# A change to a kernel

A Trainium2 kernel in Tile for eight cores. Each change is traced through the code before it is run; then its result is given, and at the end why.

## The inputs

From the reference program:

~~~python
D_MODEL = 1024
BATCH = 1
SEQ = 256
DEPTH = 2
N_HEADS = 8
HEAD_DIM = 64
V_HEAD_DIM = 2 * HEAD_DIM
ATTN_QK_W = N_HEADS * 2 * HEAD_DIM
ATTN_V_W = N_HEADS * V_HEAD_DIM
Q_BLOCK = 128
CONV_W = 1024
CONV_K = 3
NUM_BUCKETS = 32
MAX_DISTANCE = 128
FF_DENSE = 2816
N_EXPERTS = 8
TOP_K = 2
FF_EXPERT = 3584
RMS_EPS = 1e-6
IN_W = 2 * ATTN_QK_W + ATTN_V_W + 3 * CONV_W + 2 * D_MODEL
N_DENSE_LAYERS = (DEPTH + 1) // 2
N_MOE_LAYERS = DEPTH // 2
kernel_name = "hybrid_diffattn_shortconv_moe_trunk"
_drawn_inputs = setup_float32
def setup_float32(seed: int = 0) -> dict:
    key = jax.random.key(0)
    ks = jax.random.split(key, 17)
    f32 = jnp.float32
    nrm = lambda k, shape, s: (jax.random.normal(k, shape, f32) * s)
    x = jax.random.normal(ks[0], (BATCH, SEQ, D_MODEL), f32)
    rel_bias = nrm(ks[1], (NUM_BUCKETS, N_HEADS), 0.5)
    mix_norm_g = 1.0 + nrm(ks[2], (DEPTH, D_MODEL), 0.02)
    w_in = nrm(ks[3], (DEPTH, D_MODEL, IN_W), D_MODEL ** -0.5)
    lam_qk = nrm(ks[4], (DEPTH, 4, HEAD_DIM), 0.1)
    subln_g = 1.0 + nrm(ks[5], (DEPTH, V_HEAD_DIM), 0.02)
    conv_w = nrm(ks[6], (DEPTH, CONV_K, CONV_W), CONV_K ** -0.5)
    w_o_attn = nrm(ks[7], (DEPTH, ATTN_V_W, D_MODEL), ATTN_V_W ** -0.5)
    w_o_conv = nrm(ks[8], (DEPTH, CONV_W, D_MODEL), CONV_W ** -0.5)
    w_o = nrm(ks[9], (DEPTH, D_MODEL, D_MODEL), D_MODEL ** -0.5)
    ffn_norm_g = 1.0 + nrm(ks[10], (DEPTH, D_MODEL), 0.02)
    dense_w_gate_up = nrm(ks[11], (N_DENSE_LAYERS, D_MODEL, 2 * FF_DENSE), D_MODEL ** -0.5)
    dense_w_down = nrm(ks[12], (N_DENSE_LAYERS, FF_DENSE, D_MODEL), FF_DENSE ** -0.5)
    router_w = nrm(ks[13], (N_MOE_LAYERS, D_MODEL, N_EXPERTS), D_MODEL ** -0.5)
    expert_w_gate_up = nrm(ks[14], (N_MOE_LAYERS, N_EXPERTS, D_MODEL, 2 * FF_EXPERT), D_MODEL ** -0.5)
    expert_w_down = nrm(ks[15], (N_MOE_LAYERS, N_EXPERTS, FF_EXPERT, D_MODEL), FF_EXPERT ** -0.5)
    final_norm_g = 1.0 + nrm(ks[16], (D_MODEL,), 0.02)
    return {"x": x, "rel_bias": rel_bias, "mix_norm_g": mix_norm_g, "w_in": w_in,
            "lam_qk": lam_qk, "subln_g": subln_g, "conv_w": conv_w,
            "w_o_attn": w_o_attn, "w_o_conv": w_o_conv, "w_o": w_o,
            "ffn_norm_g": ffn_norm_g, "dense_w_gate_up": dense_w_gate_up,
            "dense_w_down": dense_w_down, "router_w": router_w,
            "expert_w_gate_up": expert_w_gate_up, "expert_w_down": expert_w_down,
            "final_norm_g": final_norm_g}
def setup_float32(seed=0):
    import zlib
    import numpy as np
    out = dict(_drawn_inputs(seed))
    spreads = {}
    factors = {}
    for name, (base, spread) in spreads.items():
        noise = np.random.default_rng([zlib.crc32(name.encode()), seed]).standard_normal(out[name].shape)
        drawn = base * np.exp(spread * noise) if base else spread * noise
        out[name] = __import__('jax').numpy.asarray(drawn.astype(out[name].dtype))
    for name, factor in factors.items():
        out[name] = (out[name] * factor).astype(out[name].dtype)
    return out
def setup_inputs():
    return {k: jnp.asarray(v).astype(jnp.bfloat16) for k, v in setup_float32(0).items()}
~~~

## The kernel

This version passes the check below. Parts that the changes do not touch are left out, as marked.

~~~python
import math
import numpy as np
import ml_dtypes
import concourse.bass as bass
import concourse.tile as tile
from concourse import mybir
BF = mybir.dt.bfloat16
F32 = mybir.dt.float32
H = mybir.dt.float16
I32 = mybir.dt.int32
U32 = mybir.dt.uint32
ALU = mybir.AluOpType
ACT = mybir.ActivationFunctionType
AX = mybir.AxisListType
CORES = ("core_a", "core_b", "hbm")
GROUPS = [list(range(8))]
EPS = 1e-6
FFD = 352
NCH = 14
CAP = 96
OUTSTANDING = 3
NRING = 48
# ... lines 23 to 35 left out
def _bucket(d):
    me = 16
    if d < me:
        return d
    v = np.log(np.float32(d) / np.float32(me)) / np.float32(math.log(128 / me)) * np.float32(32 - me)
    return min(me + int(np.int32(v)), 31)
def _consts():
    oh = np.zeros((33, 384), np.float32)
    for j in range(384):
        d = 255 - j
        if d >= 0:
            oh[_bucket(d), j] = 8.0
        else:
            oh[32, j] = -1e30
    return oh.astype(ml_dtypes.bfloat16)
def kernel(tc, ins, outs):
    nc = tc.nc
    out = outs[0]
    V, S, P, T = nc.vector, nc.scalar, nc.gpsimd, nc.tensor
# ... lines 55 to 59 left out
    with es:
# ... lines 61 to 63 left out
        wk = es.enter_context(tc.sbuf_pool(name="wk", bufs=1))
        acc = es.enter_context(tc.psum_pool(name="acc", bufs=4))
        aux = es.enter_context(tc.psum_pool(name="aux", bufs=3))
        dum = es.enter_context(tc.psum_pool(name="dum", bufs=1))
        dp = es.enter_context(tc.tile_pool(name="dp", bufs=1, space=bass.MemoryType.DRAM))
        hist = []
        queue = []
        def sync_dep(a, b, why):
            tc.add_manual_dep(a.ins, b.ins.name, mybir.DependencyInfo(
                mybir.DependencyClass.Sync, mybir.DependencyReason.DATA), reason=why)
        def bulk(o, i, depth=None, gate=None):
            ins_ = nc.sync.dma_start(o, i)
            depth = depth or (5 if len(hist) < 18 else OUTSTANDING)
            if len(hist) >= depth:
                sync_dep(ins_, hist[-depth], "bounded load queue")
            if gate is not None:
                sync_dep(ins_, gate, "loads after the exchange")
            hist.append(ins_)
            return ins_
        def pull(n, gate=None, depth=3):
            for _ in range(min(n, len(queue))):
                queue.pop(0)(depth, gate)
                gate = None
                if n > 4:
                    depth = 5
        def pk(ap):
            return ap.rearrange("(p k) c -> p k c", k=8)
        def rsq(o, i, scale):
            S.activation(o, i, ACT.Ln, scale=scale, bias=epst[:i.shape[0]])
            S.activation(o, o, ACT.Exp, scale=-0.5)
        def wtile():
            return ring.tile([128, 1024], BF, name="wt", tag="wt")
        def pin():
            last = {}
            for i in list(nc.cur_bb.bb.instructions):
                if getattr(i, 'engine', None) not in (mybir.EngineType.PE, mybir.EngineType.DVE, mybir.EngineType.Activation, mybir.EngineType.SP):
                    continue
                p = last.get(i.engine)
                if p is not None:
                    tc.add_manual_dep(i, p.name, mybir.DependencyInfo(
                        mybir.DependencyClass.NoSync, mybir.DependencyReason.DATA), reason="program order")
                last[i.engine] = i
        wsrc = cp.tile([128, 512], H, name="wsrc")
        V.memset(wsrc[:], 0.5)
        epst = cp.tile([128, 1], F32, name="epst")
        V.memset(epst[:], EPS)
        wps = dum.tile([128, 512], F32, name="wps")
        def warm(n):
            for _ in range(n):
                T.matmul(wps[:], lhsT=wsrc[:, 0:128], rhs=wsrc[:], start=True, stop=True)
        warm(4)
        xt = cp.tile([128, 2, 1024], BF, name="xt")
        xsrc = ins["x"][0].rearrange("(h p) d -> p h d", p=128)
        gsm = cp.tile([128, 4, 8], BF, name="gsm")
        cst = cp.tile([128, 384], H, name="cst")
        pid_v = V.partition_id()
        iof = cp.tile([128, 137], F32, name="iof")
        identf = cp.tile([128, 128], F32, name="identf")
# ... lines 122 to 126 left out
        identb = cp.tile([128, 128], BF, name="identb")
        nc.sync.dma_start(identb[:], idb[:, :])
        nc.sync.dma_start(gsm[:, 0, :], ins["mix_norm_g"][0].rearrange("(p k) -> p k", k=8))
        ident, ones, utri = cst[:, 0:128], cst[:, 128:256], cst[:, 256:384]
        S.preload_act_table_set("natural_log_exp_and_others")
        rb = cp.tile([33, 1], BF, name="rb")
        V.memset(rb[:], 1.0)
        S.dma_start(rb[0:32, :], ins["rel_bias"][:, :])
        oh = cp.tile([33, 384], BF, name="oh")
        S.dma_start(oh[:], ohd[:, :])
        onesf = cp.tile([128, 128], F32, name="onesf")
        V.memset(onesf[:], 1.0)
        lqb = cp.tile([1, 2, 4, 64], BF, name="lqb")
        sm8 = cp.tile([8, 128], BF, name="sm8")
        w_in = {}
        def load_win(l):
            src = pk(ins["w_in"][l])
            for k in range(8):
                def one(depth=None, gate=None, k=k):
                    t = wtile()
                    bulk(t[:], src[:, k, :], depth, gate)
                    w_in[l, k] = t
# ... lines 149 to 159 left out
                else:
                    queue.append(one)
        wo = {}
        def load_wo(l):
            for nm in ("w_o_conv", "w_o_attn", "w_o"):
                def one(depth=None, gate=None, nm=nm):
                    t = wtile()
                    t3 = t[:].rearrange("p (k c) -> p k c", k=8)
                    bulk(t3, pk(ins[nm][l]), depth, gate)
                    wo[nm, l] = t3
                queue.append(one)
        load_win(0)
        pid_sp = nc.sync.partition_id()
        gsrc = pk(ins["dense_w_gate_up"][0]).rearrange("p k (t c) -> p k t c", t=2)
        wgu = []
        for k in range(8):
            t = wtile()
            t3 = t[:, 0:2 * FFD].rearrange("p (t c) -> p t c", t=2)
            bulk(t3, gsrc[:, k, :, bass.ds(pid_sp * FFD, FFD)])
            wgu.append(t3)
        xr = cp.tile([128, 2, 128], BF, name="xr")
        load_wo(0)
        wdn = []
        dsrc = ins["dense_w_down"][0]
        for j in range(3):
            def one(depth=None, gate=None, j=j, n=min(128, FFD - 128 * j)):
                t = wtile()
                bulk(t[:n, :], dsrc[128 * j:128 * j + n, :], depth, gate)
                wdn.append(t)
            queue.append(one)
        gfr = cp.tile([1, 128], BF, name="gfr")
        nc.sync.dma_start(gfr[:], ins["final_norm_g"][:].unsqueeze(0))
        wrt = cp.tile([128, 8, 8], BF, name="wrt")
# ... lines 193 to 198 left out
        def load_gu(lst, off, c, hf, depth=None, gate=None):
            t = wtile()
            t3 = t[:].rearrange("p (k c) -> p k c", k=4)
            bulk(t3, egu[:, 4 * hf:4 * hf + 4, off + 256 * c:off + 256 * c + 256], depth, gate)
            lst[c][hf] = t3
        def load_dn(lst, c, hf, depth=None, gate=None):
            t = wtile()
            bulk(t[:], edn[c][:, hf, :], depth, gate)
            lst[c][hf] = t
        def queue_gu(c, wg, wu):
            for hf in range(2):
                for lst, off in ((wg, 0), (wu, 3584)):
                    queue.append(lambda depth=None, gate=None, a=(lst, off, c, hf): load_gu(*a, depth, gate))
        def queue_dn(c, wd):
            for hf in range(2):
                queue.append(lambda depth=None, gate=None, a=(wd, c, hf): load_dn(*a, depth, gate))
        for c in range(NCH + 2):
            if c < NCH:
# ... lines 217 to 220 left out
        rbb = cp.tile([33, 128], BF, name="rbb")
        bps = aux.tile([128, 512], F32, name="bps", tag="aux")
        brow = cp.tile([128, 384], BF, name="brow")
        bdr = dp.tile([128, 384], BF, name="bdr")
        bias = cp.tile([128, 256], BF, name="bias")
        skew = bdr[:, :].flatten()[127:127 + 128 * 383].rearrange("(p c) -> p c", c=383)[:, 0:256]
        g32 = cp.tile([128, 4, 8], F32, name="g32")
        V.tensor_copy(g32[:, 0, :], gsm[:, 0, :])
        xT, xss = [], []
        def x_in(h):
            ps = aux.tile([128, 8, 128], BF, name="xtp", tag="aux")
# ... lines 232 to 234 left out
            t = wk.tile([128, 8, 128], H, name=f"xa{h}", tag=f"xa{h}")
            V.tensor_tensor(t[:, 0:4, :], ps[:, 0:4, :],
                            g32[:, 0, 0:4].unsqueeze(2).to_broadcast([128, 4, 128]), ALU.mult)
            xT.append(t)
            ss = wk.tile([128, 1], F32, name=f"xss{h}")
            jk = wk.tile([128, 1024], H, name="xsq", tag="sq0")
            S.activation(jk[:], xt[:, h, :], ACT.Square, accum_out=ss[:])
            xss.append(ss)
            for k in range(4, 8):
                S.activation(t[:, k, :], ps[:, k, :], ACT.Copy, scale=g32[:, 0, k:k + 1])
# ... lines 245 to 247 left out
        def rb_(name, shape):
            return cp.tile(shape, H, name=name)
# ... lines 250 to 252 left out
        mr = [rb_(f"mr{h}", [128, 8, 128]) for h in range(2)]
        pr = [rb_(f"pr{h}", [128, 8, 128]) for h in range(2)]
        fr = [cp.tile([128, 8, 66], F32, name=f"fr{h}") for h in range(2)]
        tinyr = cp.tile([128, 8, 1], F32, name="tinyr")
        x1r = [[rb_(f"x1r{i}{h}", [128, 8, 128]) for h in range(2)] for i in range(2)]
        yr = x1r[1][0]
        shared = [t[:] for t in (*zr, *cr, *ar, *mr, *pr, *fr, tinyr, *x1r[0], *x1r[1])]
        NSEM = 30
        cc = es.enter_context(tc.collective(replica_groups=GROUPS, shared_outs=shared, sems=NSEM))
        semi = [0]
        def xchg(dst, src, pat, a2a=False, **kw):
            s = cc.sems[semi[0]]
            semi[0] += 1
            if a2a:
                inc = cc.remote_dma_broadcast_einops(dst, src, remote_sem=s, rearrange=pat, **kw)
            else:
                inc = cc.remote_dma_broadcast_einops(dst, src, remote_sem=s, repeat=pat, **kw)
            cc.wait_inc(s, inc, acquire=[dst])
        A2A = "R p S f -> S p R f"
        REMAP = "R (a b) f -> S (R a) b f"
        def sig(o, e):
            S.activation(e, e, ACT.Ln, bias=1.0)
            S.activation(o, e, ACT.Exp, scale=-1.0)
        def sq_of(xa, h):
            sq = wk.tile([128, 8, 128], H, name="sq", tag=f"sq{h}")
            V.tensor_tensor(sq[:], xa[:], xa[:], ALU.mult)
            V.tensor_tensor(sq[:, 0:4, :], sq[:, 0:4, :], sq[:, 4:8, :], ALU.add)
            return sq
        def rs_of(sq, h):
            ps = aux.tile([128, 128], F32, name="ssp", tag="aux")
            for k in range(4):
                T.matmul(ps[:], lhsT=ones, rhs=sq[:, k, :], start=(k == 0), stop=(k == 3))
            r = wk.tile([128, 128], F32, name="rs", tag=f"rs{h}")
            rsq(r[:], ps[:], 1.0 / 1024)
            return r
        qz = []
        for h in range(2):
            t = cp.tile([128, 2, 128], H, name=f"qz{h}")
            P.memset(t[:], 0.0)
            qz.append(t)
        def z_mm(pss, l, xa, h, k, m, first):
            T.matmul(pss[m // 4][:, m % 4, :], lhsT=w_in[l, k][:, m * 128:(m + 1) * 128], rhs=xa[h][:, k, :],
                     start=first, stop=(k == 7), skip_group_check=True)
        def z_out(pss, r, h, n=0):
            zs = wk.tile([128, 8, 128], H, name=f"zs{h}", tag=f"zs{h}")
            for i in range(2):
                g = V.tensor_tensor(zs[:, 4 * i:4 * i + 4, :], pss[i][:], r[:].unsqueeze(1).to_broadcast([128, 4, 128]), ALU.mult)
            xchg(zr[h][:], zs[:], A2A, a2a=True)
            pull(n, g)
        st = {}
        def conv(l, h, E):
            conv_a(l, h, E)
            conv_b(l, h, E)
        def conv_a(l, h, E):
            z = zr[h]
            u = wk.tile([128, 130], F32, name=f"u{h}", tag=f"u{h}")
            if h == 0:
                E.memset(u[:, 0:2], 0.0)
            else:
                E.tensor_copy(u[:, 0:2], st["u0"][:, 128:130])
            E.tensor_tensor(u[:, 2:130], z[:, 3, :], z[:, 5, :], ALU.mult)
            st[f"u{h}"] = u
            y = wk.tile([128, 128], F32, name=f"cy{h}", tag=f"cy{h}")
            st["cy", h] = y
            E.tensor_scalar(y[:], u[:, 2:130], smf[:, 3 * l + 2:3 * l + 3], None, ALU.mult)
        def conv_b(l, h, E):
            z, u, y = zr[h], st[f"u{h}"], st["cy", h]
            for t in (1, 0):
                wt = smf[:, 3 * l + t:3 * l + t + 1]
                if E is V:
                    V.scalar_tensor_tensor(y[:], u[:, t:t + 128], wt, y[:], ALU.mult, ALU.add)
                else:
                    y1 = wk.tile([128, 128], F32, name=f"cz{h}", tag=f"cz{h}{t}")
                    E.tensor_scalar(y1[:], u[:, t:t + 128], wt, None, ALU.mult)
                    E.tensor_tensor(y[:], y[:], y1[:], ALU.add)
            cs = wk.tile([128, 128], H, name=f"cs{h}", tag=f"cs{h}")
            g = E.tensor_tensor(cs[:], y[:], z[:, 4, :], ALU.mult)
            xchg(cr[h][:], cs[:], REMAP, sizes={"b": 8})
            pull(((0, 2), (0, 0))[l][h], g)
        def gates(h):
            g = wk.tile([128, 2, 128], F32, name=f"tg{h}", tag=f"tg{h}")
            S.activation(g[:], zr[h][:, 6:8, :], ACT.Exp, scale=-1.0)
            sig(g[:], g[:])
            st[f"tg{h}"] = g
        def vt(h):
            ps = aux.tile([128, 128], H, name="vps", tag="aux")
            T.transpose(ps[:], zr[h][:, 2, :], ident)
            v = wk.tile([128, 128], H, name=f"v{h}", tag=f"v{h}")
            S.activation(v[:], ps[:], ACT.Copy)
            st[f"v{h}"] = v
        def at1q(l, h):
            for m in range(2):
                V.tensor_copy(qz[h][64 * m:64 * m + 64, m, :], zr[h][64 * m:64 * m + 64, 0, :])
        def at1(l, h):
            nk = 128 * (h + 1)
            sp = acc.tile([128, 2, 256], F32, name="sp", tag="acc")
            for m in range(2):
                T.matmul(sp[:, m, :nk], lhsT=ident, rhs=bias[:, 256 - nk:256], start=(m == 0), stop=False, skip_group_check=True)
            for m in range(2):
                for kb in range(h + 1):
                    T.matmul(sp[:, m, kb * 128:(kb + 1) * 128], lhsT=qz[h][:, m, :],
                             rhs=zr[kb][:, 1, :], start=False, stop=True, skip_group_check=True)
            st["sp", h] = sp
        def at1n(h):
            nk = 128 * (h + 1)
            sp = st["sp", h]
            nmx = wk.tile([128, 2], F32, name="nmx", tag=f"nmx{h}")
            V.tensor_reduce(nmx[:], sp[:, :, :nk], AX.X, ALU.max)
            V.tensor_scalar(nmx[:], nmx[:], -0.125, None, ALU.mult)
            st["nmx", h] = nmx
        def at2(l, h):
            nk = 128 * (h + 1)
            sp, nmx = st["sp", h], st["nmx", h]
            pe = wk.tile([128, 2, 256], F32, name="pe", tag=f"pe{h}")
            sm = wk.tile([128, 2], F32, name="sm", tag=f"sm{h}")
            for m in (1, 0):
                S.activation(pe[:, m, :nk], sp[:, m, :nk], ACT.Exp, bias=nmx[:, m:m + 1], scale=0.125, accum_out=sm[:, m:m + 1])
            st["pe", h], st["sm", h] = pe, sm
        def at3w(l, h):
            nk = 128 * (h + 1)
            pe, sm = st["pe", h], st["sm", h]
            rc = wk.tile([128, 2], F32, name="rc", tag=f"rc{h}")
            V.reciprocal(rc[:, 1:2], sm[:, 1:2])
            V.scalar_tensor_tensor(rc[:, 0:1], rc[:, 1:2], nlam[:, l:l + 1], sm[:, 0:1], ALU.mult, ALU.mult)
            w = wk.tile([128, 256], H, name="wd", tag=f"wd{h}")
            V.scalar_tensor_tensor(w[:, :nk], pe[:, 1, :nk], rc[:, 0:1], pe[:, 0, :nk], ALU.mult, ALU.add)
            e0 = wk.tile([128, 1], F32, name="e0", tag=f"e0{h}")
            V.scalar_tensor_tensor(e0[:], sm[:, 0:1], 128 * EPS, sm[:, 0:1], ALU.mult, ALU.mult)
            st["w", h], st["e0", h] = w, e0
        def at3(l, h, nw=0):
            w = st["w", h]
            dg = wk.tile([128, 128], H, name="dg", tag=f"dg{h}")
            V.tensor_scalar(dg[:], ident, st["e0", h][:], None, ALU.mult)
            st["dg", h] = dg
            wtp = aux.tile([128, 2, 128], H, name="wtp", tag="aux")
            for kb in range(h + 1):
                T.transpose(wtp[:, kb, :], w[:, kb * 128:(kb + 1) * 128], ident)
            warm(nw)
            wT = wk.tile([128, 2, 128], H, name="wT", tag=f"wT{h}")
            V.tensor_copy(wT[:, :h + 1, :], wtp[:, :h + 1, :])
            op = acc.tile([128, 2, 128], F32, name="op", tag="acc")
            for kb in range(h + 1):
                T.matmul(op[:, 0, :], lhsT=st[f"v{kb}"][:], rhs=wT[:, kb, :], start=(kb == 0), stop=(kb == h))
            osq = wk.tile([128, 128], H, name="osq", tag=f"osq{h}")
            S.activation(osq[:], op[:, 0, :], ACT.Square)
            st["op", h], st["dg", h], st["osq", h] = op, dg, osq
        def oss(h, nw=0):
            ps = aux.tile([128, 128], F32, name="oss", tag="aux")
            T.matmul(ps[:], lhsT=ones, rhs=st["dg", h][:], start=True, stop=False)
            warm(nw)
            T.matmul(ps[:], lhsT=ones, rhs=st["osq", h][:], start=False, stop=True)
            orr = wk.tile([128, 128], F32, name="orr", tag=f"orr{h}")
            S.activation(orr[:], ps[:], ACT.Ln, scale=1.0 / 128)
            S.activation(orr[:], orr[:], ACT.Exp, scale=-0.5)
            st["orr", h] = orr
        def at4(l, h):
            op, orr = st["op", h], st["orr", h]
            a = wk.tile([128, 128], H, name=f"a{h}", tag=f"a{h}")
            g = V.scalar_tensor_tensor(a[:], op[:, 0, :], smf[:, 6 + l:7 + l], orr[:], ALU.mult, ALU.mult)
            xchg(ar[h][:], a[:], REMAP, sizes={"b": 8})
            pull(((0, 0), (3, 0))[l][h], g)
        def oconv_mm(l, h):
            cps = aux.tile([128, 128], F32, name="cps", tag="aux")
            for k in range(8):
                T.matmul(cps[:], lhsT=wo["w_o_conv", l][:, k, :], rhs=cr[h][:, k, :], start=(k == 0), stop=(k == 7))
            st["cps", h] = cps
        def oconv_v(h):
            mc = wk.tile([128, 128], F32, name=f"mc{h}", tag=f"mc{h}")
            V.tensor_tensor(mc[:], st["cps", h][:], st[f"tg{h}"][:, 1, :], ALU.mult)
            st["mc", h] = mc
        def oattn(l, h):
            aps = aux.tile([128, 128], F32, name="aps", tag="aux")
            for k in range(8):
                T.matmul(aps[:], lhsT=wo["w_o_attn", l][:, k, :], rhs=ar[h][:, k, :], start=(k == 0), stop=(k == 7))
            st["aps", h] = aps
        def oattn_v(l, h):
            aps = st["aps", h]
            ma = wk.tile([128, 128], F32, name=f"ma{h}", tag=f"ma{h}")
            g = V.tensor_tensor(ma[:], aps[:], st[f"tg{h}"][:, 0, :], ALU.mult)
            mb = wk.tile([128, 128], H, name=f"mb{h}", tag=f"mb{h}")
            g2 = V.tensor_tensor(mb[:], ma[:], st["mc", h][:], ALU.add)
            xchg(mr[h][:], mb[:], REMAP, sizes={"b": 8})
            pull(((1, 1), (1, 0))[l][h], g2 if h else g)
        def add_res(ps, h, dst, nm, n):
            xb = wk.tile([128, 128], H, name=f"xb{h}", tag=f"xb{h}")
            g = V.tensor_tensor(xb[:], ps[:], xres[h][:], ALU.add)
            xchg(dst[h][:], xb[:], REMAP, sizes={"b": 8})
            pull(n, g)
            def later():
                xn = cp.tile([128, 128], F32, name=f"{nm}{h}")
                V.tensor_tensor(xn[:], ps[:], xres[h][:], ALU.add)
                xres[h] = xn
            if h == 0:
# ... lines 446 to 448 left out
        def oproj(l, h, dst):
            ops = aux.tile([128, 128], F32, name="ops", tag="aux")
            for k in range(8):
                T.matmul(ops[:], lhsT=wo["w_o", l][:, k, :], rhs=mr[h][:, k, :], start=(k == 0), stop=(k == 7))
            add_res(ops, h, dst, f"xn{l}", (l, (13, 999)[l])[h])
# ... lines 454 to 534 left out
        def ffn_up(xa, h, sq):
            gps = []
            for j in range(3):
                n = min(128, FFD - 128 * j)
                gp = acc.tile([128, 2, 256], F32, name="gp", tag="acc")
                gps.append(gp)
                for t in range(2):
                    for k in range(8):
                        T.matmul(gp[:n, t, :128], lhsT=wgu[k][:, t, 128 * j:128 * j + n], rhs=xa[h][:, k, :],
                                 start=(k == 0), stop=(k == 7), skip_group_check=True)
                if j == 0:
                    r = rs_of(sq, h) if sq is not None else None
            return gps, r
        ths, t1s = {}, {}
        def ffn_act(gps, r, h, js):
            for j in js:
                n = min(128, FFD - 128 * j)
                gs = wk.tile([128, 2, 128], F32, name="gs", tag=("pe0", "pe1", "gs2")[j])
                V.tensor_tensor(gs[:n], gps[j][:n, :, :128], r[:n].unsqueeze(1).to_broadcast([n, 2, 128]), ALU.mult)
                th = wk.tile([128, 128], F32, name="th", tag=f"th{j}")
                S.activation(th[:n], gs[:n, 0, :], ACT.Exp, scale=-1.0)
                sig(th[:n], th[:n])
                t1 = wk.tile([128, 128], F32, name="t1", tag=f"t1{j}")
                V.tensor_tensor(t1[:n], gs[:n, 0, :], gs[:n, 1, :], ALU.mult)
                ths[h, j], t1s[h, j] = th, t1
        def ffn_hid(h):
            hid = wk.tile([128, 3, 128], H, name=f"hid{h}", tag=f"hid{h}")
            for j in range(3):
                n = min(128, FFD - 128 * j)
                V.tensor_tensor(hid[:n, j, :], t1s[h, j][:n], ths[h, j][:n], ALU.mult)
            return hid
        def ffn_down(hid, h):
            pb = wk.tile([128, 8, 128], H, name=f"pb{h}", tag=f"zs{h}")
            dps = [acc.tile([128, 4, 128], F32, name="dps", tag="acc") for _ in range(2)]
            for j in range(3):
                n = min(128, FFD - 128 * j)
                for m in range(8):
                    T.matmul(dps[m // 4][:, m % 4, :], lhsT=wdn[j][:n, m * 128:m * 128 + 128], rhs=hid[:n, j, :],
                             start=(j == 0 and m % 4 == 0), stop=(j == 2), skip_group_check=True)
            return pb, dps
        def ffn_out(pb, dps, h):
            V.tensor_copy(pb[:, 0:4, :], dps[0][:])
            g = S.activation(pb[:, 4:8, :], dps[1][:], ACT.Copy)
            xchg(pr[h][:], pb[:], A2A, a2a=True)
            pull((1, 1)[h], g)
        def ffn_sum(h, dst):
            sps = aux.tile([128, 128], F32, name="sps", tag="aux")
            for k in range(8):
                T.matmul(sps[:], lhsT=ident, rhs=pr[h][:, k, :], start=(k == 0), stop=(k == 7))
            add_res(sps, h, dst, "xf", (1, 7)[h])
        def fold_gu(ks):
            for k in ks:
                f = wgu[k].bitcast(H)
                V.tensor_scalar(f, wgu[k], g32[:, 2, k:k + 1], None, ALU.mult)
                wgu[k] = f
        def fold_in(ks):
            for k in ks:
                f = w_in[1, k][:].bitcast(H)
                if k < 4:
                    S.activation(f, w_in[1, k][:], ACT.Copy, scale=g32[:, 1, k:k + 1])
                else:
                    V.tensor_scalar(f, w_in[1, k][:], g32[:, 1, k:k + 1], None, ALU.mult)
                w_in[1, k] = f
        zp = [[acc.tile([128, 4, 128], F32, name=f"zp{i}", tag="acc") for i in range(2)] for _ in range(2)]
# ... lines 599 to 601 left out
        def rs_v():
            for h in range(2):
                d = wk.tile([128, 128], F32, name="dgx", tag=f"dgx{h}")
                V.tensor_scalar(d[:], ident, xss[h][:], None, ALU.mult)
                dgx.append(d)
        def rs_in():
            for h in range(2):
                ps = aux.tile([128, 128], F32, name="ssp", tag="aux")
                T.matmul(ps[:], lhsT=onesf[:], rhs=dgx[h][:], start=True, stop=True)
                r = wk.tile([128, 128], F32, name="rs", tag=f"rs{h}")
                rsq(r[:], ps[:], 1.0 / 1024)
                r0.append(r)
        smf = cp.tile([128, 8], F32, name="smf")
        lpr = cp.tile([1, 2, 2, 64], F32, name="lpr")
        lsm = cp.tile([1, 4], F32, name="lsm")
        lex = cp.tile([1, 4], F32, name="lex")
        lam1 = cp.tile([1, 2], F32, name="lam1")
        onef = cp.tile([1, 128], F32, name="onef")
        nlam = cp.tile([128, 2], F32, name="nlam")
        V.memset(onef[:], 1.0)
        def taps():
            ps = aux.tile([128, 8], BF, name="smp", tag="aux")
            T.transpose(ps[:], sm8[:], identb[:8, :8])
            V.tensor_copy(smf[:], ps[:])
            for l in range(2):
                V.tensor_scalar(smf[:, 6 + l:7 + l], smf[:, 6 + l:7 + l], 1.0 - lam_init[l], None, ALU.mult)
        def lam_v():
            for l in range(2):
                for c in range(2):
                    V.tensor_tensor(lpr[:, l, c, :], lqb[:, l, 2 * c, :], lqb[:, l, 2 * c + 1, :], ALU.mult)
            V.tensor_reduce(lsm[:], lpr[:].rearrange("p a b c -> p (a b) c"), AX.X, ALU.add)
            S.activation(lex[:], lsm[:], ACT.Exp)
            for l in range(2):
                V.tensor_tensor(lam1[:, l:l + 1], lex[:, 2 * l + 1:2 * l + 2], lex[:, 2 * l:2 * l + 1], ALU.subtract)
                V.tensor_scalar(lam1[:, l:l + 1], lam1[:, l:l + 1], -lam_init[l], None, ALU.add)
        def lam_bc():
            lps = aux.tile([128, 512], F32, name="lps", tag="aux")
            T.matmul(lps[:, 0:2], lhsT=onef[:], rhs=lam1[:], start=True, stop=True)
            V.tensor_copy(nlam[:], lps[:, 0:2])
        def bias_row():
            T.matmul(bps[:, :384], lhsT=rbb[:], rhs=oh[:], start=True, stop=True)
            V.tensor_copy(brow[:], bps[:, :384])
            P.dma_start(bdr[:, :], brow[:])
            P.dma_start(bias[:], skew)
        def res_in():
            for h in range(2):
                V.tensor_copy(xr[:, h, :], xt[:, h, bass.ds(pid_v * 128, 128)])
        def res_t():
            for h in range(2):
                ps = aux.tile([128, 128], BF, name="xrp", tag="aux")
                T.transpose(ps[:], xr[:, h, :], identb)
                t = cp.tile([128, 128], F32, name=f"xres{h}")
                V.tensor_copy(t[:], ps[:])
                xres.append(t)
        V.tensor_copy(rbb[:], rb[:].to_broadcast([33, 128]))
        for k, zh in ((0, 0), (1, 0), (0, 1), (2, 0), (1, 1), (3, 0), (2, 1), (4, 0),
# ... lines 658 to 660 left out
            if (k, zh) == (0, 0):
                x_in(1)
                bias_row()
                V.tensor_copy(ident, identb[:])
                V.tensor_scalar(utri, iota1, pidx, None, ALU.is_gt)
                V.tensor_copy(identf[:], identb[:])
                res_in()
                rs_v()
# ... lines 669 to 683 left out
        def fill0(i):
            if i == 0:
                fold_gu(range(4))
            if i == 1:
                fold_in(range(4))
            if i == 2:
                fold_gu(range(4, 6))
            if i == 3:
                fold_gu(range(6, 8))
# ... lines 693 to 714 left out
        def z1():
            sq = sq_of(x1r[1][0], 0)
            st["later"]()
            for h in range(2):
                pss = [acc.tile([128, 4, 128], F32, name=f"zp{i}", tag="acc") for i in range(2)]
                zs = wk.tile([128, 8, 128], H, name=f"zs{h}", tag=f"zs{h}")
# ... lines 721 to 742 left out
        gfr32 = wk.tile([1, 128], F32, name="gfr32")
        V.tensor_copy(gfr32[:], gfr[:])
        wrf = cp.tile([128, 8, 8], F32, name="wrf")
        wr2 = cp.tile([128, 8, 16], BF, name="wr2")
        def wr_prep(i):
            if i == 1:
                V.tensor_tensor(wrf[:], wrt[:], g32[:, 3, :].unsqueeze(2).to_broadcast([128, 8, 8]), ALU.mult)
                V.tensor_copy(wr2[:, :, 0:8], wrf[:])
                V.tensor_tensor(wr2[:, :, 8:16], wrf[:], wr2[:, :, 0:8], ALU.subtract)
# ... lines 752 to 756 left out
        gps = [acc.tile([128, 4, 128], F32, name="gps", tag="acc") for _ in range(2)]
        he = cp.tile([128, 8, CAP], H, name="he")
        pps, pes = [], []
        def route_a(h):
            lg = aux.tile([128, 8], F32, name="lg", tag="aux")
# ... lines 762 to 764 left out
            sq = wk.tile([128, 8, 128], H, name="tsq", tag=f"sq{h}")
            if h == 0:
                S.activation(sq[:, 0:4, :], xa[h][:, 0:4, :], ACT.Square)
                V.tensor_tensor(sq[:, 4:8, :], xa[h][:, 4:8, :], xa[h][:, 4:8, :], ALU.mult)
            else:
                V.tensor_tensor(sq[:], xa[h][:], xa[h][:], ALU.mult)
            mx = wk.tile([128, 8], F32, name="mx", tag=f"mx{h}")
            V.max(mx[:], lg[:])
            sl = cp.tile([128, 8], H, name=f"sel{h}")
            V.tensor_scalar(sl[:], lg[:], mx[:, 1:2], None, ALU.is_ge)
            sel.append(sl)
            lgl = wk.tile([128, 8], F32, name="lgl", tag=f"lo{h}")
            V.tensor_copy(lgl[:], lg[:])
            lgs.append(lgl)
            mxs.append(mx)
            ht = cp.tile([128, 8, 128], H, name=f"ht{h}")
            htok.append(ht)
            def norm():
                tss = aux.tile([128, 1], F32, name="tss", tag="aux")
                for k in range(8):
                    T.matmul(tss[:], lhsT=sq[:, k, :], rhs=ones[:, 0:1], start=(k == 0), stop=(k == 7))
                rt = wk.tile([128, 1], F32, name="rt", tag=f"rt{h}")
                rsq(rt[:], tss[:], 1.0 / 1024)
                rts.append(rt)
            if h == 1:
                norm()
            tp = [p_.tile([128, 4, 128], H, name="tp", tag=t_) for p_, t_ in ((acc, "acc"), (aux, "aux"))]
            for k in range(8):
                T.transpose(tp[k // 4][:, k % 4, :], xa[h][:, k, :], ident)
            S.activation(ht[:, 0:4, :], tp[0][:], ACT.Copy)
            if h == 0:
                V.tensor_copy(ht[:, 4:8, :], tp[1][:])
            pp = aux.tile([128, 8], F32, name="pp", tag="aux")
            if h == 1:
                T.matmul(pp[:], lhsT=ones, rhs=sel[0][:], start=True, stop=False)
            T.matmul(pp[:], lhsT=utri, rhs=sl[:], start=(h == 0), stop=True)
            pps.append(pp)
            if h == 0:
                norm()
            tps.append(tp)
        def route_b(h):
            pp = pps[h]
            p1 = cp.tile([128, 8], F32, name=f"pos{h}")
            V.scalar_tensor_tensor(p1[:], pp[:], 1.0, sel[h][:], ALU.add, ALU.mult)
            pos1.append(p1)
            pe_ = wk.tile([128, 1], F32, name="pe_", tag=f"pe_{h}")
            V.tensor_copy(pe_[:], p1[:, bass.ds(pid_v, 1)])
            pes.append(pe_)
        def route_c(h):
            d = cp.tile([128, CAP], H, name=f"D{h}")
            V.tensor_scalar(d[:], iota1[:, :CAP], pes[h][:], rts[h][:], ALU.is_equal, ALU.mult)
            D.append(d)
        route_a(0)
        route_b(0)
        warm(1)
        route_a(1)
        warm(1)
        route_c(0)
        route_b(1)
        route_c(1)
        V.tensor_copy(htok[1][:, 4:8, :], tps[1][1][:])
        for h in range(2):
            if h == 1:
                warm(1)
            for i in range(2):
                for k in range(4):
                    T.matmul(gps[i][:, k, :CAP], lhsT=htok[h][:, 4 * i + k, :], rhs=D[h][:], start=(h == 0 and k == 0), stop=(h == 1),
                             skip_group_check=True)
        for i in range(2):
            if i == 0:
                for k in (0, 2):
                    V.tensor_tensor(he[:, k:k + 2, :], gps[0][:, k:k + 2, :CAP], g32[:, 3, k:k + 2].unsqueeze(2).to_broadcast([128, 2, CAP]), ALU.mult)
            else:
                for k in range(2):
                    S.activation(he[:, 4 + k, :], gps[1][:, k, :CAP], ACT.Copy, scale=g32[:, 3, 4 + k:5 + k])
                V.tensor_tensor(he[:, 6:8, :], gps[1][:, 2:4, :CAP], g32[:, 3, 6:8].unsqueeze(2).to_broadcast([128, 2, CAP]), ALU.mult)
        ST = cp.tile([128, 2, 8, 128], H, name="ST")
        xtk = []
        def gates2(h):
            mx, rt = mxs[h], rts[h]
            mi = wk.tile([128, 8], U32, name="mi", tag=f"mi{h}")
            V.max_index(mi[:], mx[:], lgs[h][:])
            ix = wk.tile([128, 2], F32, name="ix", tag=f"ix{h}")
            V.tensor_copy(ix[:], mi[:, 0:2])
            s2 = wk.tile([128, 8], F32, name="s2", tag=f"s2{h}")
            V.tensor_scalar(s2[:], iota8, ix[:, 1:2], None, ALU.is_equal)
            df = wk.tile([128, 1], F32, name="df", tag="df")
            V.tensor_tensor(df[:], mx[:, 0:1], mx[:, 1:2], ALU.subtract)
            V.tensor_tensor(df[:], df[:], rt[:], ALU.mult)
            th = wk.tile([128, 1], F32, name="gth", tag="gth")
            S.activation(th[:], df[:], ACT.Exp, scale=-1.0)
            gg = wk.tile([128, 2], F32, name="gg", tag="gg")
            V.tensor_scalar(gg[:, 0:1], th[:], 1.0, None, ALU.add)
            V.reciprocal(gg[:, 0:1], gg[:, 0:1])
            V.tensor_tensor(gg[:, 1:2], th[:], gg[:, 0:1], ALU.mult)
            c = cp.tile([128, 8], F32, name=f"cw{h}")
            V.tensor_scalar(c[:], s2[:], gg[:, 1:2], None, ALU.mult)
            c1 = wk.tile([128, 8], F32, name="c1", tag="c1")
            V.tensor_scalar(c1[:], iota8, ix[:, 0:1], gg[:, 0:1], ALU.is_equal, ALU.mult)
            V.tensor_tensor(c[:], c[:], c1[:], ALU.add)
            cw.append(c)
        sds = []
        def st_v(h, e0):
            for e in range(4):
                d = wk.tile([128, CAP], H, name="sd", tag="sd", bufs=8)
                V.tensor_scalar(d[:], iota1[:, :CAP], pos1[h][:, e0 + e:e0 + e + 1], cw[h][:, e0 + e:e0 + e + 1], ALU.is_equal, ALU.mult)
                sds.append(d)
        def st_t(h, e0):
            tp = aux.tile([128, 4, 128], H, name="stp", tag="aux")
            for e in range(4):
                T.transpose(tp[:CAP, e, :], sds.pop(0)[:], ident)
            S.activation(ST[:CAP, h, e0:e0 + 4, :], tp[:CAP], ACT.Copy)
        def xtok(h):
            ps = aux.tile([128, 128], F32, name="xkp", tag="aux")
            T.transpose(ps[:], xres[h][:], identf)
            t = cp.tile([128, 128], F32, name=f"xtk{h}")
            V.tensor_copy(t[:], ps[:])
            xtk.append(t)
        fs = [cp.tile([128, 66], F32, name=f"fs{h}") for h in range(2)]
        ow = []
        flag = cp.tile([1, 1], I32, name="flag")
        def count():
            ps = aux.tile([128, 8], F32, name="cnt", tag="aux")
            for h in range(2):
                T.matmul(ps[:], lhsT=ones, rhs=sel[h][:], start=(h == 0), stop=(h == 1))
            mxc = wk.tile([128, 1], F32, name="mxc", tag="mxc")
            V.tensor_reduce(mxc[:], ps[:], AX.X, ALU.max)
            V.tensor_scalar(flag[:], mxc[0:1, :], float(CAP), None, ALU.is_gt)
        gfb = cp.tile([128, 128], F32, name="gfb")
        def fill(c):
            if c == 9:
                ps = aux.tile([128, 128], F32, name="gfp", tag="aux")
                T.matmul(ps[:], lhsT=onef[:], rhs=gfr32[:], start=True, stop=True)
                V.tensor_copy(gfb[:], ps[:])
            if c == 1:
                count()
            if c in (2, 3):
                gates2(c - 2)
            elif 4 <= c <= 9:
                if c > 5:
                    st_t((c - 6) // 2, 4 * ((c - 6) % 2))
                if c < 8:
                    st_v((c - 4) // 2, 4 * ((c - 4) % 2))
            elif c == 10:
                xtok(0)
                xtok(1)
            elif c == 11:
                for h in range(2):
                    V.memset(fs[h][:, 65:66], 0.0)
                    w_ = cp.tile([128, 2], F32, name=f"ow{h}")
                    V.tensor_copy(w_[:, 0:1], pos1[h][:, bass.ds(pid_v, 1)])
                    V.tensor_copy(w_[:, 1:2], cw[h][:, bass.ds(pid_v, 1)])
                    V.tensor_scalar(w_[:, 0:1], w_[:, 0:1], float(CAP), w_[:, 1:2], ALU.is_gt, ALU.mult)
                    ow.append(w_)
        hids = {}
        CT = NCH - 2
        yt, yps = [], []
        def down_t(c):
            for jj in range(2):
                for m in range(8):
                    T.matmul(yt[m // 4][:, m % 4, :CAP], lhsT=wd[c][jj][:, 128 * m:128 * m + 128], rhs=hids[c][:, jj, :],
                             start=(c == 0 and jj == 0 and m % 4 == 0), stop=(c == CT - 1 and jj == 1), skip_group_check=True)
        for c in range(NCH):
            gp = acc.tile([128, 2, 2, 128], F32, name="gp", tag="acc")
            for t, w in ((0, wg), (1, wu)):
                for jj in range(2):
                    for k in range(8):
                        T.matmul(gp[:, t, jj, :CAP], lhsT=w[c][k // 4][:, k % 4, jj * 128:jj * 128 + 128], rhs=he[:, k, :],
                                 start=(k == 0), stop=(k == 7), skip_group_check=True)
            if c == NCH - 1:
                down_t(c - 2)
                ytb = wk.tile([128, 8, CAP], H, name="ytb", tag="zs1")
                V.tensor_copy(ytb[:, 0:4, :], yt[0][:, :, :CAP])
            th = wk.tile([128, 2, CAP], F32, name="eth", tag=f"pe{c % 2}")
            S.activation(th[:], gp[:, 0, :, :CAP], ACT.Exp, scale=-1.0)
            sig(th[:], th[:])
            t1 = wk.tile([128, 2, CAP], F32, name="et1", tag=f"sq{c % 2}")
            V.tensor_tensor(t1[:], th[:], gp[:, 0, :, :CAP], ALU.mult)
            hd = wk.tile([128, 2, CAP], H, name="hd", tag="hd", bufs=4)
            V.tensor_tensor(hd[:], t1[:], gp[:, 1, :, :CAP], ALU.mult)
            hids[c] = hd
            if c == 1:
                yt.extend(acc.tile([128, 4, 128], F32, name=f"yt{i}", tag="acc") for i in range(2))
            if 2 <= c < NCH - 1:
                down_t(c - 2)
            fill(c)
        yps.extend(aux.tile([128, 512], F32, name=f"yp{i}", tag="aux") for i in range(2))
        S.activation(ytb[:, 4:8, :], yt[1][:, :, :CAP], ACT.Copy)
        def down1(c, jj):
            for i in range(2):
                T.matmul(yps[i][:CAP], lhsT=hids[c][:, jj, :], rhs=wd[c][jj][:, 512 * i:512 * i + 512],
                         start=(c == CT and jj == 0), stop=(c == NCH - 1 and jj == 1), skip_group_check=True)
        down1(CT, 0)
        for m in range(8):
            T.matmul(yps[m // 4][:CAP, 128 * (m % 4):128 * (m % 4) + 128], lhsT=ytb[:, m, :], rhs=ident,
                     start=False, stop=False, skip_group_check=True)
        down1(CT, 1)
        down1(CT + 1, 0)
        down1(CT + 1, 1)
        ys = wk.tile([128, 8, 128], H, name="ys", tag="zs0")
        V.tensor_copy(ys[:CAP, 0:4, :], yps[0][:CAP].rearrange("p (a b) -> p a b", a=4))
        S.activation(ys[:CAP, 4:8, :], yps[1][:CAP].rearrange("p (a b) -> p a b", a=4), ACT.Copy)
        xchg(yr[:CAP], ys[:CAP], A2A, a2a=True)
        fps = [aux.tile([128, 512], F32, name="fps", tag="aux")[:, 0:128], wps[:, 0:128]]
        T.matmul(fps[0], lhsT=identf[:], rhs=xtk[0][:], start=True, stop=False, skip_group_check=True)
        warm(8)
        T.matmul(fps[1], lhsT=identf[:], rhs=xtk[1][:], start=True, stop=False, skip_group_check=True)
        for h in range(2):
            for e in range(8):
                T.matmul(fps[h], lhsT=ST[:CAP, h, e, :], rhs=yr[:CAP, e, :], start=False, stop=(e == 7), skip_group_check=True)
        pin()
        del hist[:]
        over = nc.values_load(flag[0:1, 0:1], min_val=0, max_val=1)
        with tc.If(over > 0):
            hx = wk.tile([128, 8, 256], H, name="hxa", tag="hxa")
            for h in range(2):
                r = rs_of(sq_of(xa[h], h), h)
                t = wk.tile([128, 8, 128], H, name="hx", tag=f"xa{h}")
                V.tensor_tensor(t[:], xa[h][:], r[:].unsqueeze(1).to_broadcast([128, 8, 128]), ALU.mult)
                V.tensor_tensor(hx[:, :, 128 * h:128 * h + 128], t[:], g32[:, 3, :].unsqueeze(2).to_broadcast([128, 8, 128]), ALU.mult)
            yo = [[acc.tile([128, 512], F32, name="yo", tag="acc") for _ in range(2)] for _ in range(2)]
            for c in range(NCH):
                ow_ = [[[None] * 2 for _ in range(NCH)] for _ in range(3)]
                queue_gu(c, *ow_[:2])
                queue_dn(c, ow_[2])
                pull(6)
                g_, u_, d_ = (o[c] for o in ow_)
                for jj in range(2):
                    gp = aux.tile([128, 2, 256], F32, name="go", tag="aux")
                    for t, w in ((0, g_), (1, u_)):
                        for k in range(8):
                            T.matmul(gp[:, t, :], lhsT=w[k // 4][:, k % 4, jj * 128:jj * 128 + 128],
                                     rhs=hx[:, k, :], start=(k == 0), stop=(k == 7), skip_group_check=True)
                    th = wk.tile([128, 256], F32, name="oth", tag="pe0")
                    S.activation(th[:], gp[:, 0, :], ACT.Exp, scale=-1.0)
                    sig(th[:], th[:])
                    V.tensor_tensor(th[:], th[:], gp[:, 0, :], ALU.mult)
                    hd = wk.tile([128, 2, 128], H, name="ohd", tag="hd", bufs=4)
                    V.tensor_tensor(hd[:].rearrange("p a b -> p (a b)"), th[:], gp[:, 1, :], ALU.mult)
                    for h in range(2):
                        for i in range(2):
                            T.matmul(yo[h][i][:], lhsT=hd[:, h, :], rhs=d_[jj][:, 512 * i:512 * i + 512],
                                     start=(c == 0 and jj == 0), stop=(c == NCH - 1 and jj == 1))
            for h in range(2):
                yw = wk.tile([128, 8, 128], H, name="yw", tag=f"sq{h}")
                for i in range(2):
                    V.tensor_scalar(yw[:, 4 * i:4 * i + 4, :], yo[h][i][:].rearrange("p (a b) -> p a b", a=4),
                                    ow[h][:, 0:1], None, ALU.mult)
                xchg(pr[h][:], yw[:], A2A, a2a=True)
            for h in range(2):
                for k in range(8):
                    T.matmul(fps[h], lhsT=ident, rhs=pr[h][:, k, :], start=False, stop=(k == 7), skip_group_check=True)
        tiny = cp.tile([128, 1], F32, name="tiny")
        V.memset(tiny[:], 0.0)
        xchg(tinyr[:], tiny[:], "R p f -> S p R f")
        for h in range(2):
            ps = fps[h]
            V.tensor_tensor(fs[h][:, 0:64].bitcast(H), ps, gfb[:], ALU.mult)
            junk = wk.tile([128, 128], H, name="junk", tag="junk")
            S.activation(junk[:], ps, ACT.Square, accum_out=fs[h][:, 64:65])
            xchg(fr[h][:], fs[h][:], "R p f -> S p R f")
        odst = out[0].rearrange("(h p) (r f) -> h p r f", p=128, f=128)
        rrs = []
        for h in range(2):
            ss = wk.tile([128, 1], F32, name="fss", tag=f"fss{h}")
            V.tensor_reduce(ss[:], fr[h][:, :, 64], AX.X, ALU.add)
            rr = wk.tile([128, 1], F32, name="frr", tag=f"frr{h}")
            rsq(rr[:], ss[:], 1.0 / 1024)
            rrs.append(rr)
        for h in range(2):
            ob = wk.tile([128, 8, 128], BF, name="ob", tag=f"zs{h}")
            for i in range(2):
                V.tensor_scalar(ob[:, 4 * i:4 * i + 4, :], fr[h][:, 4 * i:4 * i + 4, 0:64].bitcast(H), rrs[h][:], None, ALU.mult)
                if h == 1:
                    (nc.sync, S)[i].dma_start(odst[h][:, 4 * i:4 * i + 4, :], ob[:, 4 * i:4 * i + 4, :])
            if h == 0:
                nc.sync.dma_start(odst[h], ob[:])
        pin()
~~~

## The check

Each version is built for the chip and then run in the instruction-level simulator with its race detector on. The run must end, and the outputs must be finite and agree with the reference within bounds. A version can fail by a data race, a semaphore race, a deadlock, NaN or inf, wrong values, a read of memory that it has not written, or a refusal by the build. The simulator fills memory that was never written with NaN and refuses most reads of bytes that still belong to an earlier tile. Tile gives a tile its slot at its first write; tiles of one tag take their slots in the order in which the code first writes them, while other ready work may be reordered; a deadlock over slots is found when the kernel is built.

## Change 1, to the kernel above

~~~diff
--- before.py
+++ after.py
@@ -972,6 +972,11 @@
         for h in range(2):
             for e in range(8):
                 T.matmul(fps[h], lhsT=ST[:CAP, h, e, :], rhs=yr[:CAP, e, :], start=False, stop=(e == 7), skip_group_check=True)
+        extra = []
+        for h in range(2):
+            t = wk.tile([128, 128], F32, name=f"extra{h}", tag=f"t1{h}")
+            V.memset(t[:], 0.0)
+            extra.append(t)
         pin()
         del hist[:]
         over = nc.values_load(flag[0:1, 0:1], min_val=0, max_val=1)
@@ -1012,16 +1017,19 @@
                                     ow[h][:, 0:1], None, ALU.mult)
                 xchg(pr[h][:], yw[:], A2A, a2a=True)
             for h in range(2):
+                ps = aux.tile([128, 128], F32, name="ops2", tag="aux")
                 for k in range(8):
-                    T.matmul(fps[h], lhsT=ident, rhs=pr[h][:, k, :], start=False, stop=(k == 7), skip_group_check=True)
+                    T.matmul(ps[:], lhsT=ident, rhs=pr[h][:, k, :], start=(k == 0), stop=(k == 7))
+                V.tensor_copy(extra[h][:], ps[:])
         tiny = cp.tile([128, 1], F32, name="tiny")
         V.memset(tiny[:], 0.0)
         xchg(tinyr[:], tiny[:], "R p f -> S p R f")
         for h in range(2):
-            ps = fps[h]
-            V.tensor_tensor(fs[h][:, 0:64].bitcast(H), ps, gfb[:], ALU.mult)
+            tot = wk.tile([128, 128], F32, name="tot", tag=f"th{h}")
+            V.tensor_tensor(tot[:], fps[h], extra[h][:], ALU.add)
+            V.tensor_tensor(fs[h][:, 0:64].bitcast(H), tot[:], gfb[:], ALU.mult)
             junk = wk.tile([128, 128], H, name="junk", tag="junk")
-            S.activation(junk[:], ps, ACT.Square, accum_out=fs[h][:, 64:65])
+            S.activation(junk[:], tot[:], ACT.Square, accum_out=fs[h][:, 64:65])
             xchg(fr[h][:], fs[h][:], "R p f -> S p R f")
         odst = out[0].rearrange("(h p) (r f) -> h p r f", p=128, f=128)
         rrs = []
~~~

### Trace

1. The hunks in order.
   - Hunk 1, before the first `pin()`: two wk tiles `extra0` and `extra1`, F32 [128, 128], tags `t10` and `t11`, each zeroed by `V.memset`.
   - Hunk 2, inside `tc.If(over > 0)`: the eight `ident` matmuls per half now go to a new aux tile `ops2` (one PSUM bank), and `V.tensor_copy(extra[h][:], ps[:])` follows.
   - Hunk 3, after the If: `tot`, F32 [128, 128], tags `th0` and `th1`, receives `fps[h] + extra[h]`. The multiply by `gfb` and the Square read `tot` instead of `fps[h]`.
   - No semaphore count, `xchg` call or remote buffer is altered.

2. Do tags `t10` and `t11` fit and come free? `ffn_act` writes `t1 = wk.tile([128, 128], F32, name="t1", tag=f"t1{j}")` for j = 0, 1, 2, so the slots are 512 bytes per partition, the same as `extra`. Wk has `bufs=1`. The earlier tiles are last read in `ffn_hid` by `V.tensor_tensor(hid[:n, j, :], t1s[h, j][:n], ths[h, j][:n], ALU.mult)`, and the printed MoE phase uses other tags (`et1` uses `sq0`/`sq1`). Those reads are on the Vector queue, ahead of the memset, and `pin()` keeps that program order. The new tile waits for a release that does not depend on it. There is no cycle and no space growth.

3. Do the two `extra` tiles share a slot? For h = 0 the tag is `t10`, for h = 1 it is `t11`. Both live from the memset to the last add. Inside the If the wk tags are `hxa`, `xa{h}`, `sq{h}`, `rs{h}`, `pe0`, `hd`; none is `t1*`. Neither tile can be displaced there.

4. Is `extra` written before it is read on both branches? With the branch skipped, the last writer is `V.memset(t[:], 0.0)`, which covers all 128 by 128 elements. With it taken, `V.tensor_copy(extra[h][:], ps[:])` covers the same bytes after the memset, on the same engine and the same tile. The reader `V.tensor_tensor(tot[:], fps[h], extra[h][:], ALU.add)` follows the If. The Trainium skill's VectorE page warns that the drain alone does not make a same-engine read after write safe. Here both accesses name a tile tracked by the dependency hook, so the needed semaphore wait is emitted.

5. PSUM slots for `ops2`: aux has 3 buffers. `fps[0]` holds one from its `identf` matmul until the `tot` add. The two `yps` tiles are last read by the two `ys` copies before the exchange, so two slots come back. Inside the If, `rs_of` takes `ssp` twice, and then `go` is written 14 × 2 = 28 times, each released after its Exp and two multiplies. `ops2` for h = 0 takes a free slot and h = 1 the other, or the first again. Each is released by its own `tensor_copy`. The acc pool has `yo` in all four slots and is not asked for more. No tile waits on a later one.

6. Accumulation in `ops2`: k = 0 has `start=True`, k = 1 to 6 neither flag, k = 7 `stop=True`. The output is 128 F32 columns, 512 bytes of one 2 KiB bank, all 128 partitions. The PSUM page says a `first_mm` matmul clears bits over the whole bank and overwrites its output. As `ops2` has its bank alone, neither `fps[0]` nor `wps` loses bits. Stale contents of the slot cannot enter the sum.

7. Does removing the in-If accumulation hurt `fps`? Its group is now complete before the If: the `identf` matmul starts it, eight `ST` matmuls add with `start=False`, and e = 7 stops. For `fps[1] = wps[:, 0:128]`, `warm(8)` writes all of `wps` before the `identf` matmul for half 1, whose `start=True` clears and overwrites. No `warm` follows in the printed code, inside the If included (`rs_of` has none). The warm values cannot leak into the output.

8. Does the first read of `fps` across the If have its producer ordered? The last TensorE write lies before the branch in the same trace, and the Vector add after it reads the same tile. That is a tracked cross-engine dependency; `values_load` and the If do not change which tile it names. In the taken branch TensorE writes only the banks of `ssp`, `go`, `yo` and `ops2`, all distinct live tiles, so a PSUM collision with the `fps` read would need a shared bank, and none is shared.

9. Operand legality. The add has one PSUM input (`fps[h]`) and one SBUF input, both F32 [128, 128], within the skill's limit of one PSUM tensor input on VectorE. The next multiply has two SBUF inputs, `tot` and `gfb`, both from partition 0, and writes `fs[h][:, 0:64].bitcast(H)`, which is 128 fp16 elements as before. Square reads SBUF F32 and accumulates into `fs[h][:, 64:65]`. The copy from `ops2` is PSUM F32 to SBUF F32. GpSimd is not involved.

10. Is `tot` safe in `th0`/`th1`? Those tags hold `th` from `ffn_act`, F32 [128, 128], last read in `ffn_hid`. `gates2` uses tag `gth` and the expert loop uses `pe{c % 2}`, so neither collides. For h = 0 `tot` sits in `th0`, is read by the multiply and by Square, and the h = 1 tile sits in `th1`. ScalarE's Square now waits for one Vector add; that add waits for nothing on ScalarE that comes later. Some lines of the earlier mix phases are left out, but they precede these tiles in first-write order.

11. Values. Before, the taken branch gave `fps + sum_k pr[h][:, k, :]`, summed in PSUM; now the same two parts are summed in F32 by VectorE. In the skipped branch 0.0 is added. Both `fs` columns come from `tot`, so the norm and the scaled row agree. The change in rounding is at F32 level, far below the fp16 store.

12. Names and exchanges. `ps` after the If is not read, since the loop uses `tot`. `t` is rebound at kernel level, as the If body also rebinds it; the printed closures that use `t` bind it inside themselves. The `xchg` calls keep number and order, so `semi` meets the same indices below `NSEM = 30`, and `acquire=[dst]` still covers `pr[h]` before the `ops2` matmuls.

13. Weighing: no fault was found. The riskiest new access is the read of `extra[h]` after a branch that may be skipped; the line that closes it is `V.memset(t[:], 0.0)` ahead of the If. Next is the slot for `ops2`, closed by the release of `yps` after `ys`. The forecast is that the version will pass, with a small remainder for the builder's handling of tiles carried across the If.

Verdict before the run: it passes the check (chance of passing: 91 in 100).

### Result

The version deadlocked.

~~~text
concourse.bass_interp.DeadlockException: Deadlock detected!
Tile ssp_2722 (needed by I-2717, BassTileConditionalBlock from kernel.py::983) is waiting for a slot of tag 'aux' of pool 'aux' (bufs=3); only 1 of that tag's slots is held (by fps_2672), but this control-flow block can't start until as many are free as its body uses.
If the tiles on a line above must be live at the same time, raise bufs= for their tag or give some of them another tag.
Core 0, ins I-3735, InstRemoteDMABroadcastHostgenTriggerAnt from kernel.py::269 deadlocked waiting for instruction I-3712, InstRemoteWaitInc from kernel.py::270 to start in instruction I-3735
Core 0, ins I-3736, InstRemoteWaitInc from kernel.py::270 deadlocked waiting for instruction I-3735, InstRemoteDMABroadcastHostgenTriggerAnt from kernel.py::269 to complete in instruction I-3736
Core 0, ins I-3738, InstTensorTensor from kernel.py::1029 deadlocked waiting for instruction I-3722, InstTensorCopy from kernel.py::1023 to complete in instruction I-3738
Core 0, ins I-3739, InstTensorTensor from kernel.py::1030 deadlocked waiting for instruction I-3738, InstTensorTensor from kernel.py::1029 to complete in instruction I-3739
Core 0, ins I-3741, InstActivation from kernel.py::1032 deadlocked waiting for instruction I-3738, InstTensorTensor from kernel.py::1029 to complete in instruction I-3741
Core 0, ins I-3742, InstRemoteDMABroadcastHostgenTriggerAnt from kernel.py::269 deadlocked waiting for instruction I-3739, InstTensorTensor from kernel.py::1030 to complete in instruction I-3742
Core 0, ins I-3742, InstRemoteDMABroadcastHostgenTriggerAnt from kernel.py::269 deadlocked waiting for instruction I-3741, InstActivation from kernel.py::1032 to complete in instruction I-3742
Core 0, ins I-3742, InstRemoteDMABroadcastHostgenTriggerAnt from kernel.py::269 deadlocked waiting for instruction I-3736, InstRemoteWaitInc from kernel.py::270 to start in instruction I-3742
[cut]
~~~

## Trying a fix

The message says that the block at kernel.py::983, `with tc.If(over > 0):`, cannot start: its body needs more free slots of `aux` (bufs=3) than exist while `fps_2672` holds one. So the body uses all three. `ssp` twice, 28 `go` and two `ops2` tiles can spread over three. The old body wrote `fps[h]` itself, so its held slot likely counted inside the block. The change redirects those matmuls to `ops2`, yet its add at 1029 reads `fps[0]` after the block: the block waits for that release, and the add waits for the block's copy at 1023. The other printed lines follow from this; the list is cut. A repair must end the life of `fps[0]` before the If. Raising bufs would need a ninth PSUM bank. Copying both sums to SBUF keeps the separate `ops2` group and `extra`.

~~~diff
--- before.py
+++ after.py
@@ -973,9 +973,12 @@
             for e in range(8):
                 T.matmul(fps[h], lhsT=ST[:CAP, h, e, :], rhs=yr[:CAP, e, :], start=False, stop=(e == 7), skip_group_check=True)
-        extra = []
+        extra, tots = [], []
         for h in range(2):
             t = wk.tile([128, 128], F32, name=f"extra{h}", tag=f"t1{h}")
             V.memset(t[:], 0.0)
             extra.append(t)
+            tot = wk.tile([128, 128], F32, name=f"tot{h}", tag=f"th{h}")
+            V.tensor_copy(tot[:], fps[h])
+            tots.append(tot)
         pin()
         del hist[:]
@@ -1026,6 +1029,6 @@
         xchg(tinyr[:], tiny[:], "R p f -> S p R f")
         for h in range(2):
-            tot = wk.tile([128, 128], F32, name="tot", tag=f"th{h}")
-            V.tensor_tensor(tot[:], fps[h], extra[h][:], ALU.add)
+            tot = tots[h]
+            V.tensor_tensor(tot[:], tot[:], extra[h][:], ALU.add)
             V.tensor_tensor(fs[h][:, 0:64].bitcast(H), tot[:], gfb[:], ALU.mult)
             junk = wk.tile([128, 128], H, name="junk", tag="junk")
~~~

The copies become the last readers of `fps`, so all three `aux` slots can be free before the block. Space does not grow: `tot0` and `tot1` keep tags `th0` and `th1`, which the body does not use, and PSUM stays at eight banks. The F32 copy loses nothing, and the in-place add covers identical elements. The remaining risk is another slot or ordering demand of the block that this message hid; apart from `extra`, the earlier body already used the same `wk` and `acc` tags. Chance of passing: 88 in 100.

The patched version passed the check.

The run confirms that ending the life of `fps[0]` before the If cures the deadlock in the check; the patched version was not run on a chip. It does not show why the earlier body fitted, nor that a repair "must" end that life, as the try says: a body that uses fewer `aux` slots was not tried. The separate `ops2` sums and `extra` stay. The price is two Vector copies before the block, and the final add no longer reads PSUM. The copy of `fps[1]`, which lies in `wps`, was not tested alone and frees no `aux` slot. The printed code shows no other place to mend.

## Why change 1 failed

The deciding rule comes from the message: a control-flow block waits until as many slots are free "as its body uses". Before the change the body still accumulated into `fps[h]`, which likely counted the held slot as one of the block's own. That accounting, and whether the added `ops2` matters on its own, were not run separately.

On a chip. The build stops while the instructions are being ordered, so no program exists and nothing reaches a chip.

The trace in hindsight. Step 5 went wrong. It saw that `fps[0]` holds one slot "until the `tot` add", then assumed that tiles inside the If take slots one at a time: "`ops2` for h = 0 takes a free slot", "No tile waits on a later one." An If is scheduled as one discrete unit, and by the message here all three `aux` slots that its body uses had to be free before it could start.

The printed code showed what to count: `bufs=3`, and one tile held from before `with tc.If(over > 0)` to after it. The version before the change had both and passed, so they were a reason to check and no proof of a deadlock. The rule that the block waits for its slots appears in the message. The message prints no number for the demand; three is inferred from the refusal with one of three slots held. The pass of the patched version, which frees that slot before the block, agrees with it.

Step 7 examined the removed `fps` matmuls for values only, not for what their absence does to the slot. What step 10 says of ScalarE holds, but it did not ask what else the `tot` add waits for: the `extra` copy in the If, which makes the release of `fps[0]` wait for the block. Step 13 repeats the error of step 5: the release of `yps` after `ys` gives back two slots and does not close the question of `ops2`.

To carry over. When a tile that the body does not use stays live across a Tile If and its tag also serves the body, compare the slots left with those the whole body uses, because the block starts only when they are all free, likely apart from slots already held by tiles that the body itself uses. Do so again when a change adds tiles of that tag to the body, or removes the body's own use of the held tile, which may be counted differently while the body uses it.
